# A change to a kernel

A Trainium2 kernel in raw Bass. Each change is traced through the code before it is run; then its result is given, and at the end why.

## The inputs

From the reference program:

~~~python
D_MODEL = 1024
BATCH = 1
SEQ = 256
DEPTH = 2
D_MIX = D_MODEL
HEAD_DIM = 64
RET_HEADS = 4
RET_WIDTH = RET_HEADS * HEAD_DIM
RET_CHUNK = 128
ROPE_BASE = 10000.0
NSA_HEADS = 8
NSA_KV_HEADS = 2
NSA_GROUP = NSA_HEADS // NSA_KV_HEADS
NSA_WIDTH = NSA_HEADS * HEAD_DIM
NSA_KV_WIDTH = NSA_KV_HEADS * HEAD_DIM
CMP_LEN = 32
CMP_STRIDE = 16
SEL_LEN = 64
N_SELECT = 16
WINDOW = 512
NSA_QBLOCK = 64
N_BRANCH = 3
FORCE_SCORE = 1.0e4
LRU_WIDTH = D_MIX - RET_WIDTH - NSA_WIDTH
LRU_BLOCKS = 4
LRU_BLOCK_DIM = LRU_WIDTH // LRU_BLOCKS
CONV_WIDTH = 4
LRU_C = 8.0
DEEPNORM_ALPHA = (2.0 * DEPTH) ** 0.25
DEEPNORM_BETA = (8.0 * DEPTH) ** -0.25
LN_EPS = 1e-5
IN_SIZES = (RET_WIDTH,) * 4 + (NSA_WIDTH,) + (NSA_KV_WIDTH,) * 6 + (NSA_WIDTH, NSA_HEADS * N_BRANCH, LRU_WIDTH, LRU_WIDTH)
D_IN = sum(IN_SIZES)
IN_SPLIT_POINTS = tuple(int(v) for v in np.cumsum(IN_SIZES)[:-1])
DEPTH_2 = 1
GRID_W = 64
CTX_LEN = 256
EPS = 1e-6
MLSTM_HEADS = 4
MLSTM_DH = 128
MLSTM_CHUNK = 128
def setup_inputs(seed=0):
    out = dict(first_inputs(seed))
    for name, value in second_inputs(seed + 1).items():
        if name != "x":
            out[name + "_2"] = value
    return out
def setup_inputs(seed=0):
    import zlib
    import numpy as np
    out = dict(_drawn_inputs(seed))
    spreads = {}
    factors = {'lru_b_a': 8.0,
     'lru_b_x': 8.0,
     'norm_mix_g_2': 3.138,
     'mlstm_norm_g_2': 16.994,
     'attn_q_norm_g_2': 8.0,
     'attn_k_norm_g_2': 8.0,
     'attn_sink_2': 8.0,
     'norm_ffn_g_2': 4.5}
    for name, (base, spread) in spreads.items():
        noise = np.random.default_rng([zlib.crc32(name.encode()), seed]).standard_normal(out[name].shape)
        drawn = base * np.exp(spread * noise) if base else spread * noise
        out[name] = __import__('jax').numpy.asarray(drawn.astype(out[name].dtype))
    for name, factor in factors.items():
        out[name] = (out[name] * factor).astype(out[name].dtype)
    return out
~~~

## The kernel

This version passes the check below. Parts that the changes do not touch are left out, as marked.

~~~python
import concourse.bass as bass
from concourse import mybir
from contextlib import ExitStack
import numpy as np
F32 = mybir.dt.float32
I32 = mybir.dt.int32
U32 = mybir.dt.uint32
ALU = mybir.AluOpType
ACT = mybir.ActivationFunctionType
AX = mybir.AxisListType
P = 128
D = 1024
KC = D // P
S = 256
TT = S // P
DEPTH = 2
HD = 64
# ... lines 18 to 25 left out
MH = 4
# ... lines 27 to 44 left out
C_ID = 0
# ... lines 46 to 51 left out
C_SINB = C_COSB + TT * HD
C_MM = C_SINB + TT * HD
# ... lines 54 to 59 left out
C_END = C_ONE + 1
# ... lines 61 to 64 left out
V_ADA = V_MG + 2
# ... lines 66 to 83 left out
    half = HD // 2
# ... lines 85 to 97 left out
    full = np.full((P, P), NEG)
# ... lines 99 to 114 left out
def view(ap, offset, dims):
    return bass.AP(ap.tensor, ap.offset + offset, [list(ap.ap[0])] + [list(d) for d in dims])
def every(ap, n, axis=1):
# ... lines 118 to 120 left out
def program(nc, a, out):
    ctx = ExitStack()
    sems = {}
    def sem(name):
        if name not in sems:
            sems[name] = ctx.enter_context(nc.semaphore(name))
        return sems[name]
    def sb(name, width, dt=F32):
        return ctx.enter_context(nc.sbuf_tensor(name, [P, width], dt))
    with ctx:
        const = sb("const", C_END)
# ... lines 132 to 134 left out
        hT_all = sb("hT", KC * 512)
# ... lines 136 to 138 left out
        def take_small(n):
            at = used["s"]
            used["s"] += n
            assert used["s"] <= SMALL
            return small[:, at:at + n]
# ... lines 144 to 167 left out
        ident = const[:, C_ID:C_ID + P]
        x3 = x[:, :].rearrange("p (t d) -> p t d", t=TT)
        hT = hT_all[:, :].rearrange("p (k s) -> p k s", k=KC)
# ... lines 171 to 205 left out
        cond = [take(D).rearrange("p (k c) -> p k c", k=4), hT[:, 0:4, 0:S]]
        cond_tmp = [probsT[:, j, :].rearrange("p (k c) -> p k c", k=4) for j in range(2)]
        sq_out = hT[:, 4:8, 0:S]
        used["a"] = 0
        mkT = take(MH * 512).rearrange("p (h s) -> p h s", h=MH)
        mv = take(4 * 512).rearrange("p (t c) -> p t c", t=4)
        akv = take(4 * 256).rearrange("p (t c) -> p t c", t=4)
# ... lines 213 to 219 left out
        rt_b = take(512)
        aq = take(TT * 512).rearrange("p (t c) -> p t c", t=TT)
        probs2 = take(3 * 512).rearrange("p (j c) -> p j c", j=3)
        probs2T = take(2 * 512).rearrange("p (j c) -> p j c", j=2)
        hl = take(TT * D).rearrange("p (t d) -> p t d", t=TT)
        mqT = take(MH * S).rearrange("p (h s) -> p h s", h=MH)
# ... lines 226 to 228 left out
        soft = hl
        softT = arena[:, 9 * D + TT * 512:9 * D + TT * 512 + 2 * D].rearrange("p (j c) -> p j c", j=2)
        aT = take(4 * S).rearrange("p (k s) -> p k s", k=4)
        norm_g = take(512)
        gates = take(8 * 512).rearrange("p (j c) -> p j c", j=8)
        rows_at = used["a"]
# ... lines 235 to 241 stand in the diff
        assert used["a"] <= ARENA
        used["a"] = 9 * D
        h2 = take(TT * D).rearrange("p (t d) -> p t d", t=TT)
        pqT = take(16 * S).rearrange("p (l s) -> p l s", l=16)
        score = take(TT * 16 * NKEY).rearrange("p (t l n) -> p t l n", t=TT, l=16)
        cand = take(TOPK * TOPK)
        hot, hot_b = rt_b[:, 0:TOPK * TOPK], rt_b[:, TOPK * TOPK:2 * TOPK * TOPK]
# ... lines 249 to 270 left out
        pair = ([arena[:, r * 2 * D:(r + 1) * 2 * D] for r in range(3)] + [take(2 * D) for _ in range(3)]
# ... lines 272 to 290 left out
        sub = hT[:, :, 0:S].rearrange("p k (j n) -> p k j n", j=2)
# ... lines 292 to 298 left out
        neg_max = take_small(6 * 2).rearrange("p (j b) -> p j b", j=6)
        sums = take_small(TT * 24).rearrange("p (t h b) -> p t h b", t=TT, h=8)
        gates3 = take_small(TT * 24).rearrange("p (t h b) -> p t h b", t=TT, h=8)
        coef = take_small(4).rearrange("p (g b) -> p g b", g=2)
        coef_c = take_small(8)
        cmax = take_small(8)
        sp4 = take_small(DEPTH * 2)
        hbias = take_small(DEPTH * 4)
        stat = take_small(16)
        stat2 = take_small(16)
        var = take_small(16)
        rstd = take_small(16)
        bn = take_small(12).rearrange("p (j c) -> p j c", j=2)
        mvar = take_small(2)
        half8 = const[:, C_NEGHALF:C_NEGHALF + 8]
        sink = take_small(8)
        negsink = take_small(8)
        qk_g = take_small(2 * HD).rearrange("p (j d) -> p j d", j=2)
        nmA = take_small(TT * 8).rearrange("p (t h) -> p t h", t=TT)
        den = take_small(TT * 8).rearrange("p (t h) -> p t h", t=TT)
# ... lines 319 to 327 stand in the diff
        wg2 = take_small(KC * 16).rearrange("p (k c) -> p k c", k=KC)
        modT = take_small(6 * KC * 2).rearrange("p (m k j) -> p m k j", m=6, k=KC)
        gate_tok = take_small(4 * 16).rearrange("p (t c) -> p t c", t=4)
        lam_a = take_small(4)
        lam_b = take_small(4)
        lam_c = take_small(4)
        lam_d = take_small(4)
        lam_e = take_small(4)
        lam_f = take_small(4)
        sumsq = take_small(8)
# ... lines 338 to 343 left out
        def full(eng, name):
            j = jobs[name]
            eng.wait_ge(bank_full[j.bank], j.nth + 1)
            return psum[j.bank]
        def free(ins, name):
            ins.then_inc(bank_free[jobs[name].bank], 1)
        def taken(eng, name):
            j = jobs[name]
            eng.wait_ge(bank_free[j.bank], j.nth + 1)
        w_full = [sem(f"w_full{s}") for s in range(NW)]
        def width(chunk):
            if chunk[0] == "w1" and chunk[2] == 4:
                return KC * 280
            if chunk[0] == "w2" and chunk[2] == 2:
# ... lines 358 to 370 left out
        def _(pe):
            def job(name, kind="rot"):
                n = count[kind]
                count[kind] += 1
                bank, nth = (n % NBANK, n // NBANK) if kind == "rot" else (NBANK + n % NACC, n // NACC)
                jobs[name] = Done(bank, nth)
                if nth:
                    pe.wait_ge(bank_free[bank], nth)
                return psum[bank]
            def finish(ins, name):
                ins.then_inc(bank_full[jobs[name].bank], 1)
# ... lines 382 to 385 left out
            def w_used(chunk, name):
                chunk_last[chunk] = name
# ... lines 388 to 421 left out
            def transposes(name, blocks):
                bank = job(name)
                for j, blk in enumerate(blocks):
                    rows_in = blk.ap[0][1]
                    cols = blk.ap[-1][1]
                    ins = pe.transpose(bank[0:cols, j * P:j * P + rows_in], blk, ident[0:rows_in, 0:rows_in])
                finish(ins, name)
# ... lines 429 to 705 left out
            def attn_scores(p):
                t, r = rounds[p]
                for g in range(2):
                    half = slice(g * HD, (g + 1) * HD)
                    bank = job(("as", 2 * p + g))
                    finish(pe.matmul(bank[:, :], aqT[half, r, t * P:(t + 1) * P], akT[half, :], start=True, stop=True),
# ... lines 712 to 716 left out
            def attn_values(p):
                t, r = rounds[p]
                if r == 0:
                    job(("ao", t), "acc")
                bank = psum[jobs[("ao", t)].bank]
                for g in range(2):
                    taken(pe, ("aT_", 2 * p + g))
                for s in range(4):
                    for g in range(2):
                        half = slice(g * HD, (g + 1) * HD)
                        ins = pe.matmul(bank[half, r * P:(r + 1) * P], akv[:, s, P + g * HD:P + (g + 1) * HD],
                                        softT[:, p % 2, g * 512 + s * P:g * 512 + (s + 1) * P], start=(s == 0), stop=(s == 3))
                if r == 3:
                    finish(ins, ("ao", t))
            def branch_gate(n):
                c, t, q = n // 4, (n // 2) % 2, n % 2
                w = weights(("w2", 0, 6 + c)).rearrange("p (k c) -> p k c", k=KC)
                project(("gate", n), [hlT[:, k, t * P:(t + 1) * P] for k in range(KC)], w[:, :, q * S:(q + 1) * S], S)
                if n % 4 == 3:
                    w_used(("w2", 0, 6 + c), ("gate", n))
            def branch(name, src, half, t):
# ... lines 738 to 743 stand in the diff
                attn_transposes(p)
                if p + 2 < len(rounds):
                    attn_scores(p + 2)
                if p:
                    attn_values(p - 1)
# ... lines 749 to 777 stand in the diff
                taken(pe, ("mT_", i))
                for s in range(4):
                    ins = pe.matmul(bank[:, h * P:(h + 1) * P], probs2T[:, i % 2, s * P:(s + 1) * P],
# ... lines 781 to 813 stand in the diff
                    transposes(("gT", t, half), [mrg[:, t, (4 * half + j) * P:(4 * half + j + 1) * P] for j in range(4)])
            def out_rows(half, t):
                w = weights(("wo2", 0, half)).rearrange("p (k c) -> p k c", k=KC)
                project(("wo2", half, t), [mrgT[:, k, t * P:(t + 1) * P] for k in range(KC)], w, 512)
                if t:
                    w_used(("wo2", 0, half), ("wo2", half, t))
            def key_scores(t, j):
                bank = job(("ps", t, j))
# ... lines 822 to 825 left out
                finish(ins, ("ps", t, j))
            def first_queries(t):
# ... lines 828 to 832 left out
                bank = job(("pq0", t))
                for b in range(4):
                    ins = project_t(bank, b * P, w, b * P, xT[:, :, t * P:(t + 1) * P], P)
                finish(ins, ("pq0", t))
                for half in range(2):
                    transposes(("h2", t, half), [xT[:, 4 * half + j, t * P:(t + 1) * P] for j in range(4)])
            def queries(c, b):
                w = weights(("pq", 0, c)).rearrange("p (k c) -> p k c", k=KC)
                finish(project_t(job(("pq", c, b)), 0, w, b * P, xT, S), ("pq", c, b))
                if b == 3:
                    w_used(("pq", 0, c), ("pq", c, b))
            def key_scores_of(t, c):
                for b in range(4):
# ... lines 846 to 851 stand in the diff
            merged_transposes(1)
            out_rows(1, 0)
            for half in range(2):
                taken(pe, ("gT", 1, half))
# ... lines 856 to 858 left out
            pe.wait_ge(sem("in_sk"), 16)
# ... lines 860 to 862 left out
            w_used(("pq", 0, 0), ("pq0", 1))
# ... lines 864 to 867 left out
            for t in range(TT):
                sums_of = [job(("pv", t, half), "acc") for half in range(2)]
                for n in range(EH * TOPK):
                    at = t * EH * TOPK + n
                    pe.wait_ge(sem("diag_ready"), at + 1)
                    for half in range(2):
                        ins = pe.matmul(sums_of[half][:, :], diag[:, at % NDIAG, :], v_row[slot_of[at]][:, half * 512:(half + 1) * 512],
                                        start=(n == 0), stop=(n == EH * TOPK - 1), skip_group_check=True)
                        if n == EH * TOPK - 1 and half == 0:
                            finish(ins, ("pv", t, 0))
# ... lines 878 to 887 left out
        def _(sp):
            sp.dma_start(ident, a["const"][:, C_ID:C_ID + P]).then_inc(sem("in_ident"), 16)
            for t in range(TT):
                sp.dma_start(x3[:, t, :], a["x"][t * P:(t + 1) * P, :]).then_inc(sem(f"in_x{t}"), 16)
            for chunk in chunks:
                s, nth = place[chunk]
                if nth:
                    last = chunks[chunks.index(chunk) - NW]
                    if last[0] == "ada":
                        sp.wait_ge(sem("ada_used"), last[2] + 1)
                    else:
                        full(sp, chunk_last[last])
                kind, L, c = chunk
                dst = slot(chunk)
                src = {"cmp": lambda: a["cmp"][L], "w1": lambda: a["w1b"][L] if c == 4 else a["w1"][L, c if c < 4 else c - 1],
# ... lines 903 to 905 left out
                       "br": lambda: a["br"][c], "wo2": lambda: a["wo2"][c], "pq": lambda: a["pq"][c]}[kind]()
                sp.dma_start(dst, src).then_inc(w_full[s], 16)
                if kind == "w1" and c == 3:
                    if L:
                        sp.wait_ge(sem("x_next"), TT * L)
                    for j, name in enumerate(("ln_g", "ln_b")):
                        sp.dma_start(ln_gb[:, j, :], a[name][L:L + 1, :].to_broadcast([P, D])).then_inc(sem("in_ln"), 16)
                    if L == DEPTH - 1:
                        sp.dma_start(hc_x, a["ctx"].rearrange("(t p) d -> p t d", p=P)).then_inc(sem("in_ctx"), 16)
                if chunk == ("w1", 0, 1):
                    sp.dma_start(par[:, :], a["par"]).then_inc(sem("in_const"), 16)
                    sp.dma_start(const[:, P:], a["const"][:, P:]).then_inc(sem("in_const"), 16)
                if chunk == ("w1", 0, 2):
                    sp.dma_start(wg2, a["wg2"]).then_inc(sem("in_small"), 16)
                    sp.dma_start(sink, a["sink"].to_broadcast([P, 8])).then_inc(sem("in_small"), 16)
                    sp.dma_start(qk_g[:, 0, :], a["q_g"].to_broadcast([P, HD])).then_inc(sem("in_small"), 16)
                    sp.dma_start(qk_g[:, 1, :], a["k_g"].to_broadcast([P, HD])).then_inc(sem("in_small"), 16)
# ... lines 923 to 930 stand in the diff
                    sp.dma_start(norm_g, a["norm_g"].to_broadcast([P, 512])).then_inc(sem("in_norm_g"), 16)
            for t in range(TT):
                sp.wait_ge(sem("result"), t + 1)
                sp.dma_start(out[t * P:(t + 1) * P, :], x3[:, t, :]).then_inc(sem("stored"), 16)
            sp.wait_ge(sem("stored"), 16 * TT)
        @block.scalar
        def _(act):
            def link(ins, name, counts={}):
                counts[name] = counts.get(name, 0) + 1
                ins.then_inc(sem(name), 1)
                act.wait_ge(sem(name), counts[name])
            def copy(dst, src, scale=1.0):
                return act.activation(dst, src, ACT.Copy, scale=scale)
# ... lines 944 to 946 left out
            def modulated(name, t, half, shift, j, at):
                bank = full(act, (name, t, half))
                for b in range(4):
                    k = 4 * half + b
                    ins = act.activation(hT[:, k, at + t * P:at + (t + 1) * P], bank[:, b * P:(b + 1) * P], ACT.Identity,
                                         scale=modT[:, shift + 1, k, j:j + 1], bias=modT[:, shift, k, j:j + 1])
                free(ins, (name, t, half))
            def gate_diagonal(m):
                if m == 0:
                    act.wait_ge(sem("ada_bias"), 3)
                for k in range(KC):
                    ins = copy(g_diag[:, k * P:(k + 1) * P], ident, modT[:, 3 * m + 2, k, 0:1])
# ... lines 959 to 977 left out
            def branch_gate(n):
                bank = full(act, ("gate", n))
                free(act.activation(gates[:, n // 2, (n % 2) * S:(n % 2 + 1) * S], bank[:, 0:S], ACT.Tanh, scale=0.5), ("gate", n))
            for L in range(DEPTH):
# ... lines 982 to 985 left out
                if L == 0:
                    act.wait_ge(sem("lam_abs"), 1)
                    act.activation(lam_c, lam_b, ACT.Exp, scale=-1.0).then_inc(sem("lam_exp"), 1)
                    act.wait_ge(sem("in_cond"), 32)
                    for j in range(2):
                        act.activation(cond_tmp[j], cond[j], ACT.Tanh, scale=0.5).then_inc(sem("cond_tanh"), 1)
                    act.wait_ge(sem("lru_pad"), 1)
                for t in range(TT):
                    bank = full(act, ("lxg", L, t))
                    copy(lru_x[:, :, 3 + t * P:3 + (t + 1) * P], bank[:, 0:2 * P].rearrange("p (b s) -> p b s", b=2))
                    act.activation(tanh_buf[:, 0, t * 2 * P:(t + 1) * 2 * P], bank[:, 2 * P:4 * P], ACT.Tanh,
                                   scale=0.5).then_inc(sem("lg_tanh"), 1)
# ... lines 998 to 1002 left out
                for name, dst, col in (("lr", lru_r, 0), ("li", lru_i, 2)):
                    bank = full(act, (name, L))
                    for b in range(2):
                        ins = act.activation(dst[:, b, :], bank[:, b * S:(b + 1) * S], ACT.Tanh, scale=0.5,
                                             bias=hbias[:, L * 4 + col + b:L * 4 + col + b + 1])
# ... lines 1008 to 1012 left out
                if L == DEPTH - 1:
                    act.wait_ge(sem("in_ctx"), 16)
                    for t in range(TT):
                        act.activation(sq_out, hc_x[:, t, :].rearrange("p (k c) -> p k c", k=4), ACT.Square,
                                       accum_out=sumsq[:, t:t + 1]).then_inc(sem("rms_sq"), 1)
# ... lines 1018 to 1024 left out
                act.activation(lru_a, lru_r, ACT.Exp).then_inc(sem("lru_a"), 1)
                act.activation(lru_t, lru_r, ACT.Tanh).then_inc(sem("lru_a"), 1)
                def value_gate(t):
# ... lines 1028 to 1031 left out
                    act.activation(tanh_buf[:, 1 - t, 0:S], bank[:, S:2 * S], ACT.Tanh, scale=0.5).then_inc(sem("rg_tanh"), 1)
# ... lines 1033 to 1036 left out
                for t in range(TT):
                    act.wait_ge(sem("cmp_sub"), TT * L + t + 1)
                    act.activation(cmp_s[:, t, :, :], cmp_s[:, t, :, :], ACT.Exp).then_inc(sem("cmp_probs"), 1)
# ... lines 1040 to 1042 left out
                def exps(p):
                    t, r = rounds[p]
                    nk = (t + 1) * P
                    for g in range(2):
# ... lines 1047 to 1049 left out
                        for b in range(2):
                            ins = act.activation(of_pair(probs, p, g)[:, b * nk:(b + 1) * nk], bank[:, b * nk:(b + 1) * nk],
                                                 ACT.Exp, bias=neg_max[:, i % 6, b:b + 1],
                                                 accum_out=sums[:, t, 4 * g + r, b + 1:b + 2])
                        free(ins, ("ns", L, i))
                def gate_tanh(piece):
                    bank = full(act, ("ng", L, piece))
                    taken(act, ("rvg", L, piece // 2))
                    act.activation(tanh_buf[:, 1 - piece // 2, (piece % 2) * S:(piece % 2 + 1) * S], bank[:, 0:S], ACT.Tanh,
                                   scale=0.5).then_inc(sem("ng_tanh"), 1)
# ... lines 1060 to 1094 left out
            for t in range(TT):
                act.wait_ge(sem("x_next"), TT * (DEPTH - 1) + t + 1)
                act.activation(hl[:, t, :], x3[:, t, :], ACT.Square, accum_out=sumsq[:, 2 + t:3 + t]).then_inc(sem("rms_sq"), 1)
# ... lines 1098 to 1115 left out
            act.activation(rt_a[0:8, :], rt_a[0:8, :], ACT.Exp, scale=-1.0).then_inc(sem("fgate_exp"), 1)
# ... lines 1117 to 1119 left out
            for tt in range(2, 4):
                bank = full(act, ("mv", tt))
                free(copy(mv[:, tt, :], bank[:, :]), ("mv", tt))
            for j in range(2):
                bank = full(act, ("mq", j))
                free(copy(mqT[:, 2 * j:2 * j + 2, :], bank[:, :].rearrange("p (b s) -> p b s", b=2)), ("mq", j))
# ... lines 1126 to 1130 left out
            bank = full(act, ("fc",))
            free(copy(fcol.rearrange("p d t c -> p (d t c)"), bank[:, 0:2 * TT * 8]), ("fc",))
            def attn_exp(p):
                t, r = rounds[p]
                for g in range(2):
# ... lines 1136 to 1138 left out
                    free(act.activation(soft[:, p % 2, g * 512:(g + 1) * 512], bank[:, :], ACT.Exp, bias=nmA[:, t, h:h + 1],
                                        accum_out=den[:, t, h:h + 1]), ("as", 2 * p + g))
                act.wait_ge(sem("sink_sub"), p + 1)
                e = 2 * (p % 4)
                act.activation(es[:, e:e + 2], es[:, e:e + 2], ACT.Exp).then_inc(sem("sink_exp"), 1)
            attn_exp(0)
            attn_exp(1)
            for p in range(len(rounds)):
                bank = full(act, ("aT_", 2 * p))
                free(copy(softT[:, p % 2, 0:512], bank[:, :]), ("aT_", 2 * p))
                if p + 2 < len(rounds):
                    attn_exp(p + 2)
# ... lines 1151 to 1170 stand in the diff
            for t in range(TT):
                bank = full(act, ("gT", t, 0))
                free(copy(mrgT[:, 0:4, t * P:(t + 1) * P], bank[:, :].rearrange("p (j s) -> p j s", j=4)), ("gT", t, 0))
            def x1_squares(t):
                act.wait_ge(sem("x1"), t + 1)
                act.activation(h2[:, t, :], x3[:, t, :], ACT.Square, accum_out=sumsq[:, t:t + 1]).then_inc(sem("rms_sq"), 1)
# ... lines 1177 to 1181 left out
            def choice_exp(head):
                act.wait_ge(sem("top_sub"), head + 1)
                s, e = (head % 2) * TOPK, (head % 2) * 4
                act.activation(bexp[:, s:s + TOPK], best[:, s:s + TOPK], ACT.Exp, bias=esum[:, e:e + 1],
                               accum_out=esum[:, e + 1:e + 2]).then_inc(sem("top_exp"), 1)
# ... lines 1187 to 1232 left out
        def _(dve):
            counts = {}
            def link(ins, name="dve_step"):
                counts[name] = counts.get(name, 0) + 1
                ins.then_inc(sem(name), 1)
                dve.wait_ge(sem(name), counts[name])
            def tt(o, p, q, op):
                return dve.tensor_tensor(o, p, q, op)
            def ts(o, p, s1, op0, s2=None, op1=None):
                if op1 is None:
                    return dve.tensor_scalar(o, p, s1, None, op0)
                return dve.tensor_scalar(o, p, s1, s2, op0, op1)
            def stt(o, p, s, q, op0, op1):
                return dve.scalar_tensor_tensor(o, p, s, q, op0, op1)
# ... lines 1247 to 1291 left out
            def add_bias(m0, m1):
                bias = par[:, V_ADA + m0 * KC:V_ADA + m1 * KC]
# ... lines 1294 to 1317 left out
            def rms_rows(dst, t, ss, squares):
                dve.wait_ge(sem("rms_sq"), squares)
# ... lines 1320 to 1322 left out
            for L in range(DEPTH):
# ... lines 1324 to 1428 left out
                def retention(t):
                    heads = y[:, t, 0:S].rearrange("p (h d) -> p h d", h=4)
                    centred = tmp_a[:, 0:S].rearrange("p (h d) -> p h d", h=4)
                    squares = tmp_b[:, 0:S].rearrange("p (h d) -> p h d", h=4)
# ... lines 1433 to 1562 left out
            for t in range(TT):
# ... lines 1564 to 1575 left out
                link(tt(rt_b.rearrange("p (n a d) -> p n a d", n=8, a=2),
                        q3.rearrange("p n (a d) -> p n a d", a=2)[:, :, ::-1, :],
                        every(sin.rearrange("p (a d) -> p a d", a=2), 8), ALU.mult))
                link(tt(aq[:, t, :].rearrange("p (r g d) -> p g r d", r=4, g=2),
                        rt_a.rearrange("p (g r d) -> p g r d", g=2, r=4),
                        rt_b.rearrange("p (g r d) -> p g r d", g=2, r=4), ALU.add), "aq")
            link(ts(negsink, sink, -1.0, ALU.mult))
            def attn_max(p):
                t, r = rounds[p]
                for g in range(2):
                    h = 4 * g + r
                    bank = full(dve, ("as", 2 * p + g))
                    edge, m = (slice(3 * P, 4 * P), C_TRIL) if t == 0 else (slice(2 * P, 3 * P), C_TRIU)
                    link(tt(bank[:, edge], bank[:, edge], const[:, m:m + P], ALU.add))
                    link(dve.tensor_reduce(stat[:, g:g + 1], bank[:, :], AX.X, ALU.max, negate=True))
                    link(tt(nmA[:, t, h:h + 1], stat[:, g:g + 1], negsink[:, h:h + 1], ALU.min), "attn_max")
                e = 2 * (p % 4)
                link(tt(es[:, e:e + 2], nmA[:, t, r:8:4], sink[:, r:8:4], ALU.add), "sink_sub")
            def attn_scale(p):
# ... lines 1595 to 1598 left out
                e = 2 * (p % 4)
                link(tt(es[:, e:e + 2], es[:, e:e + 2], den[:, t, r:8:4], ALU.add))
                link(dve.reciprocal(es[:, e:e + 2], es[:, e:e + 2]))
                both = soft[:, p % 2, :].rearrange("p (g k) -> p g k", g=2)
                link(tt(both, both, every(es[:, e:e + 2], 512, 2), ALU.mult), "attn_scaled")
# ... lines 1604 to 1609 stand in the diff
            for p in range(len(rounds)):
                bank = full(dve, ("aT_", 2 * p + 1))
                free(dve.tensor_copy(softT[:, p % 2, 512:1024], bank[:, :]), ("aT_", 2 * p + 1))
                if p + 1 < len(rounds):
                    attn_scale(p + 1)
                if p + 2 < len(rounds):
                    attn_max(p + 2)
# ... lines 1617 to 1667 stand in the diff
                free(tt(rt_a.rearrange("p (h d) -> p h d", h=MH), bank[:, :].rearrange("p (h d) -> p h d", h=MH),
                        every(rstd[:, 0:4], MD, 2), ALU.mult), ("mo", t))
                taken(dve, ("mo", t))
                link(stt(rt_a, rt_a, 0.5, norm_g, ALU.mult, ALU.mult))
                taken(dve, ("mog", t))
# ... lines 1673 to 1685 stand in the diff
            def out_rows(half, t):
                c = slice(half * 512, (half + 1) * 512)
                bank = full(dve, ("wo2", half, t))
                free(stt(rt_a, bank[:, :], 0.5, gate_mix[:, c], ALU.mult, ALU.mult), ("wo2", half, t))
# ... lines 1690 to 1695 stand in the diff
            rms_rows(h2, 0, sumsq[:, 0:1], 5)
            modulated("pT", 0, 1, 3, 0, S)
            out_rows(0, 1)
            def step(ins):
                ins.then_inc(sem("choose_step"), 1)
# ... lines 1701 to 1703 left out
            def choose(head, part):
                s, e = head % 2, (head % 2) * 4
                t, h = divmod(head, EH)
                top = best[:, s * TOPK:(s + 1) * TOPK]
                first, second = score[:, t, 2 * h, :], score[:, t, 2 * h + 1, :]
                a8, a16 = slice(0, 8), slice(8, TOPK)
                b8, b16 = slice(TOPK, TOPK + 8), slice(TOPK + 8, 2 * TOPK)
# ... lines 1711 to 1717 left out
                elif part == 1:
                    step(dve.max_index(topi[:, a8], tops[:, a8], first))
                    step(dve.match_replace(work_a, tops[:, a8], first, -3e38))
                elif part == 2:
                    step(dve.max_index(topi[:, b8], tops[:, b8], second))
                    step(dve.match_replace(work_b, tops[:, b8], second, -3e38))
                elif part == 3:
# ... lines 1725 to 1735 left out
                elif part == 7:
                    step(dve.match_replace(work, top[:, a8], cand, -3e38))
                    step(dve.max_index(bpos[:, a8], top[:, a8], cand))
                    ts(esum[:, e:e + 1], top[:, 0:1], -1.0, ALU.mult).then_inc(sem("top_neg"), 1)
# ... lines 1740 to 1761 left out
                else:
                    stt(idx[:, s * TOPK:(s + 1) * TOPK], sel1, float(NKEY), sel2, ALU.mult, ALU.add).then_inc(sem("idx_ready"), 1)
# ... lines 1764 to 1769 left out
            def weigh(head):
# ... lines 1771 to 1779 left out
                for r in range(TOPK):
# ... lines 1781 to 1784 left out
                    dve.tensor_tensor_reduce(out=u_row[slot_r], in0=u_row[slot_r], in1=h2[:, t, :], scale=1.0, scalar=0.0, op0=ALU.mult,
                                             op1=ALU.add, accum_out=dots[:, s * TOPK + r:s * TOPK + r + 1]).then_inc(sem("dots"), 1)
# ... lines 1787 to 1799 left out
                    stt(g_in[:, two], g_sq[:, two], GELU_C, hd, ALU.add, ALU.mult).then_inc(sem("gelu_in"), 1)
# ... lines 1801 to 1804 left out
                    stt(wcur[:, four], g_tanh[:, two], 1.0, g_dot[:, two], ALU.add, ALU.mult).then_inc(sem("w_ready"), 1)
# ... lines 1806 to 1830 left out
        def _(pool):
# ... lines 1832 to 1863 left out
def layout(i):
# ... lines 1865 to 1906 left out
    mq, mk, mv, mo, mg, aq, ak, av, gm, ga = [np.arange(p, q) for p, q in zip(at[:-1], at[1:])]
# ... lines 1908 to 1931 left out
~~~

## The check

Each version is built for the chip and then run in the instruction-level simulator with its race detector on. The run must end, and the outputs must be finite and agree with the reference within bounds. A version can fail by a data race, a semaphore race, a deadlock, NaN or inf, wrong values, a read of memory that it has not written, or a refusal by the build. The simulator fills memory that was never written with NaN and refuses most reads of bytes that still belong to an earlier tile.

## Change 1, to the kernel above

~~~diff
--- before.py
+++ after.py
@@ -235,7 +235,8 @@
         take(8 * 512)
         rows = [arena[0:8, rows_at + j * 512:rows_at + (j + 1) * 512] for j in range(8)]
         m_lat = aqT.rearrange("p r s -> p (r s)").rearrange("p (t c) -> p t c", t=TT)
-        dw = hl.rearrange("p t (j c) -> p (t j) c", j=2)
+        dw = [hT[:, 2 * j:2 * j + 2, 0:S] for j in range(4)], [hl[:, j // 2, (j % 2) * 512:(j % 2 + 1) * 512].rearrange(
+            "p (a c) -> p a c", a=2) for j in range(4)]
         mT = mkT[:, 0:2, :].rearrange("p a (b s) -> p (a b) s", b=2)
         mrg = arena[:, rows_at:rows_at + 2 * D].rearrange("p (t d) -> p t d", t=TT)
         mrgT = arena[:, rows_at + 2 * D:rows_at + 4 * D].rearrange("p (k s) -> p k s", k=KC)
@@ -319,9 +320,9 @@
         es = take_small(8)
         fcol = take_small(2 * TT * 8).rearrange("p (d t c) -> p d t c", d=2, t=TT)
         mu = take_small(4)
-        negmu = take_small(4)
-        flo_in = take_small(4)
-        flo_e = take_small(4)
+        negmu_of = [take_small(4) for _ in range(2)]
+        flo_in_of = [take_small(4) for _ in range(2)]
+        flo_e_of = [take_small(4) for _ in range(2)]
         mden = take_small(4)
         mabs = take_small(4)
         mrec = take_small(4)
@@ -738,6 +739,17 @@
                 wb = weights(("br", 0, half)).rearrange("p (k c) -> p k c", k=KC)
                 k0 = 0 if name == "bm" else 4
                 project((name, half, t), [src[:, k, t * P:(t + 1) * P] for k in range(4)], wb[:, k0:k0 + 4, :], 512)
+            def key_rows(h):
+                for d in range(2):
+                    c = d * 4 + h
+                    bank = job(("G", d, h))
+                    finish(pe.matmul(bank[:, :], ident[0:8, c:c + 1].to_broadcast([8, P]), rows[5 + d],
+                                     start=True, stop=True), ("G", d, h))
+            def mlstm_scores(h):
+                for t in range(TT):
+                    bank = job(("qk", h, t))
+                    finish(pe.matmul(bank[:, :], mqT[:, h, t * P:(t + 1) * P], mkT[:, h, :], start=True, stop=True),
+                           ("qk", h, t))
             attn_scores(0)
             attn_scores(1)
             for p in range(len(rounds)):
@@ -749,29 +761,33 @@
                 if 1 <= p < 7:
                     branch_gate(2 * p - 2)
                     branch_gate(2 * p - 1)
+                if p == 6:
+                    for n in range(4):
+                        taken(pe, ("mkc", n))
+                        taken(pe, ("mvc", 4 + n))
+                    for j in range(2):
+                        taken(pe, ("mkl", j))
+                        taken(pe, ("mv", 2 + j))
+                        taken(pe, ("mq", j))
+                    key_rows(0)
+                if p == 7:
+                    mlstm_scores(0)
+                    key_rows(1)
+            branch_gate(12)
             attn_values(len(rounds) - 1)
-            for n in range(4):
-                taken(pe, ("mkc", n))
-                taken(pe, ("mvc", 4 + n))
-            for j in range(2):
-                taken(pe, ("mkl", j))
-                taken(pe, ("mv", 2 + j))
-                taken(pe, ("mq", j))
-            def key_rows(h):
-                for d in range(2):
-                    c = d * 4 + h
-                    bank = job(("G", d, h))
-                    finish(pe.matmul(bank[:, :], ident[0:8, c:c + 1].to_broadcast([8, P]), rows[5 + d],
-                                     start=True, stop=True), ("G", d, h))
-            def mlstm_scores(h):
-                for t in range(TT):
-                    bank = job(("qk", h, t))
-                    finish(pe.matmul(bank[:, :], mqT[:, h, t * P:(t + 1) * P], mkT[:, h, :], start=True, stop=True),
-                           ("qk", h, t))
+            def between(n):
+                if n < 4:
+                    branch_gate(12 + n)
+                elif n < 8:
+                    if n == 4:
+                        for t in range(TT):
+                            taken(pe, ("ao", t))
+                    branch("ba", aT, (n - 4) // 2, n % 2)
+            def mlstm_transposes(i):
+                pe.wait_ge(sem("mlstm_s"), i + 1)
+                transposes(("mT_", i), [probs2[:, i % 2, j * P:(j + 1) * P] for j in range(4)])
             def mlstm_values(i):
                 h, t = mitems[i]
-                pe.wait_ge(sem("mlstm_s"), i + 1)
-                transposes(("mT_", i), [probs2[:, i % 2, j * P:(j + 1) * P] for j in range(4)])
                 if h == 0:
                     job(("mo", t), "acc")
                 bank = psum[jobs[("mo", t)].bank]
@@ -781,33 +797,27 @@
                                     mv[:, s, h * P:(h + 1) * P], start=(s == 0), stop=(s == 3))
                 if h == MH - 1:
                     finish(ins, ("mo", t))
-            key_rows(0)
-            mlstm_scores(0)
             for h in range(MH):
-                if h + 1 < MH:
-                    key_rows(h + 1)
                 for t in range(TT):
                     i = TT * h + t
-                    if i < 4:
-                        branch_gate(12 + i)
-                    else:
-                        if i == 4:
-                            taken(pe, ("ao", 0))
-                            taken(pe, ("ao", 1))
-                        branch("ba", aT, (i - 4) // 2, i % 2)
+                    mlstm_transposes(i)
+                    between(i + 1)
                     mlstm_values(i)
-                if h + 1 < MH:
-                    mlstm_scores(h + 1)
-            for t in range(TT):
+                    if t == 0 and h + 1 < MH:
+                        mlstm_scores(h + 1)
+                if h + 2 < MH:
+                    key_rows(h + 2)
+            def latent_transposes(t):
                 pe.wait_ge(sem("m_lat"), t + 1)
                 transposes(("mT", t), [m_lat[:, t, j * P:(j + 1) * P] for j in range(4)])
-            for t in range(TT):
-                taken(pe, ("mT", t))
-            for t in range(TT):
-                for half in range(2):
-                    branch("bm", mT, half, t)
-            for half in range(2):
-                w_used(("br", 0, half), ("bm", half, 1))
+            latent_transposes(0)
+            taken(pe, ("mT", 0))
+            branch("bm", mT, 0, 0)
+            branch("bm", mT, 1, 0)
+            latent_transposes(1)
+            taken(pe, ("mT", 1))
+            branch("bm", mT, 0, 1)
+            w_used(("br", 0, 0), ("bm", 0, 1))
             def merged_transposes(t):
                 for half in range(2):
                     pe.wait_ge(sem("mrg"), 2 * t + half + 1)
@@ -846,6 +856,8 @@
                     taken(pe, ("pq", c, b))
                 key_scores(t, c)
             merged_transposes(0)
+            branch("bm", mT, 1, 1)
+            w_used(("br", 0, 1), ("bm", 1, 1))
             for half in range(2):
                 taken(pe, ("gT", 0, half))
             out_rows(0, 0)
@@ -923,8 +935,8 @@
                     for j in range(2):
                         sp.dma_start(cond[j], a["cond"][j:j + 1, :].to_broadcast([P, D]).rearrange("p (k c) -> p k c", k=4)
                                      ).then_inc(sem("in_cond"), 16)
-                if chunk == ("br", 0, 0):
-                    full(sp, ("akv", 1))
+                if chunk == ("wo2", 0, 0):
+                    full(sp, ("mo", 1))
                     sp.dma_start(hT[:, :, 0:S], a["sk"].rearrange("p (k c) -> p k c", k=KC)).then_inc(sem("in_sk"), 16)
                 if chunk == ("w2", 0, 3):
                     sp.wait_ge(sem("x_next"), TT * DEPTH)
@@ -1151,20 +1163,30 @@
                 if 1 <= p < 7:
                     branch_gate(2 * p - 2)
                     branch_gate(2 * p - 1)
-            for h in range(MH):
+            def mlstm_weights(h):
                 act.wait_ge(sem("mlstm_mu"), h + 1)
                 for j in range(4):
-                    act.activation(dw[:, j, :], dw[:, j, :], ACT.Exp, bias=negmu[:, j:j + 1]).then_inc(sem("mlstm_w"), 1)
-                act.activation(flo_e, flo_in, ACT.Exp).then_inc(sem("mlstm_w"), 1)
+                    act.activation(dw[h % 2][j], dw[h % 2][j], ACT.Exp, bias=negmu_of[h % 2][:, j:j + 1]).then_inc(sem("mlstm_w"), 1)
+                act.activation(flo_e_of[h % 2], flo_in_of[h % 2], ACT.Exp).then_inc(sem("mlstm_w"), 1)
+            def squares(t):
+                bank = full(act, ("mo", t))
+                act.activation(dw[0][t], bank[:, :].rearrange("p (a c) -> p a c", a=2), ACT.Square).then_inc(sem("mlstm_sq"), 1)
+            mlstm_weights(0)
+            branch_gate(12)
+            for h in range(MH):
+                if h == 0:
+                    mlstm_weights(1)
                 for t in range(TT):
                     i = TT * h + t
-                    if i < 4:
-                        branch_gate(12 + i)
                     bank = full(act, ("mT_", i))
                     free(copy(probs2T[:, i % 2, :], bank[:, :]), ("mT_", i))
-            for t in range(TT):
-                bank = full(act, ("mo", t))
-                act.activation(dw[:, t, :], bank[:, :], ACT.Square).then_inc(sem("mlstm_sq"), 1)
+                    if i < 3:
+                        branch_gate(13 + i)
+                    if i == 6:
+                        squares(0)
+                if h + 2 < MH:
+                    mlstm_weights(h + 2)
+            squares(1)
             for t in range(TT):
                 bank = full(act, ("mT", t))
                 free(copy(mT[:, :, t * P:(t + 1) * P], bank[:, :].rearrange("p (j s) -> p j s", j=4)), ("mT", t))
@@ -1604,6 +1626,22 @@
             def attn_out(t):
                 bank = full(dve, ("ao", t))
                 free(dve.tensor_copy(aT[:, :, t * P:(t + 1) * P], bank[:, :].rearrange("p (r s) -> p r s", r=4)), ("ao", t))
+            def row_maxima(h):
+                negmu, flo_in = negmu_of[h % 2], flo_in_of[h % 2]
+                for d in range(2):
+                    bank = full(dve, ("G", d, h))
+                    for t in range(TT):
+                        m = C_MM + (d * TT + t) * 512
+                        j = d * TT + t
+                        ins = dve.tensor_tensor_reduce(out=dw[h % 2][j], in0=bank[:, :].rearrange("p (a c) -> p a c", a=2),
+                                                       in1=const[:, m:m + 512].rearrange("p (a c) -> p a c", a=2), scale=1.0,
+                                                       scalar=0.0, op0=ALU.add, op1=ALU.max, accum_out=mu[:, j:j + 1])
+                    free(ins, ("G", d, h))
+                    taken(dve, ("G", d, h))
+                link(ts(negmu, mu, -1.0, ALU.mult))
+                ft = view(fcol, h, [[TT * 8 + 4, 2], [8, TT]])
+                link(stt(flo_in.rearrange("p (d t) -> p d t", d=2), ft, -1.0, negmu.rearrange("p (d t) -> p d t", d=2),
+                         ALU.mult, ALU.add), "mlstm_mu")
             attn_max(0)
             attn_max(1)
             attn_scale(0)
@@ -1617,51 +1655,20 @@
                 modulation(8 + p // 2, (2 * (p % 2), 2 * (p % 2) + 1))
                 if p == 4:
                     attn_out(0)
+                if p == 6:
+                    taken(dve, ("fc",))
+                    row_maxima(0)
+            row_maxima(1)
             attn_out(1)
             add_bias(3, 5)
             gain(4, V_GFFN, "ffn_gain")
-            taken(dve, ("fc",))
-            for h in range(MH):
-                for d in range(2):
-                    bank = full(dve, ("G", d, h))
-                    for t in range(TT):
-                        m = C_MM + (d * TT + t) * 512
-                        j = d * TT + t
-                        ins = dve.tensor_tensor_reduce(out=dw[:, j, :], in0=bank[:, :], in1=const[:, m:m + 512], scale=1.0,
-                                                       scalar=0.0, op0=ALU.add, op1=ALU.max, accum_out=mu[:, j:j + 1])
-                    free(ins, ("G", d, h))
-                    taken(dve, ("G", d, h))
-                link(ts(negmu, mu, -1.0, ALU.mult))
-                ft = view(fcol, h, [[TT * 8 + 4, 2], [8, TT]])
-                link(stt(flo_in.rearrange("p (d t) -> p d t", d=2), ft, -1.0, negmu.rearrange("p (d t) -> p d t", d=2),
-                         ALU.mult, ALU.add), "mlstm_mu")
-                dve.wait_ge(sem("mlstm_w"), 5 * (h + 1))
-                for t in range(TT):
-                    bank = full(dve, ("qk", h, t))
-                    for d in range(2):
-                        j = d * TT + t
-                        ins = dve.tensor_tensor_reduce(out=dw[:, j, :], in0=bank[:, :], in1=dw[:, j, :], scale=1.0,
-                                                       scalar=0.0, op0=ALU.mult, op1=ALU.add, accum_out=mden[:, j:j + 1])
-                    free(ins, ("qk", h, t))
-                    taken(dve, ("qk", h, t))
-                link(stt(mabs, mden, -1.0, mden, ALU.mult, ALU.max))
-                link(tt(mabs, mabs, flo_e, ALU.max))
-                link(dve.reciprocal(mrec, mabs))
-                for t in range(TT):
-                    i = TT * h + t
-                    if i >= 2:
-                        full(dve, ("mT_", i - 2))
-                    link(ts(probs2[:, i % 2, :], dw[:, t, :], mrec[:, t:t + 1], ALU.mult))
-                    link(stt(probs2[:, i % 2, :], dw[:, TT + t, :], mrec[:, TT + t:TT + t + 1], probs2[:, i % 2, :],
-                             ALU.mult, ALU.add), "mlstm_s")
-                    if i >= 4:
-                        half = (i - 4) // 2
-                        bank = full(dve, ("ba", half, t))
-                        free(stt(mrg[:, t, half * 512:(half + 1) * 512], gates[:, half * 4 + 2 + t, :], 1.0, bank[:, :],
-                                 ALU.add, ALU.mult), ("ba", half, t))
-            for t in range(TT):
+            def split(ap):
+                return ap.rearrange("p (a c) -> p a c", a=2)
+            def latent(t):
                 dve.wait_ge(sem("mlstm_sq"), t + 1)
-                link(dve.tensor_reduce(stat[:, 0:4], dw[:, t, :].rearrange("p (h d) -> p h d", h=MH), AX.X, ALU.add))
+                for a in range(2):
+                    ins = dve.tensor_reduce(stat[:, 2 * a:2 * a + 2], dw[0][t][:, a, :].rearrange("p (h d) -> p h d", h=2), AX.X, ALU.add)
+                link(ins)
                 link(ts(var[:, 0:4], stat[:, 0:4], 1.0 / MD, ALU.mult, EPS_RMS, ALU.add))
                 inverse_root(4)
                 bank = full(dve, ("mo", t))
@@ -1673,13 +1680,48 @@
                 if t == 0:
                     dve.wait_ge(sem("in_norm_g"), 16)
                 link(stt(m_lat[:, t, :], mo_t[:, t, :], 1.0, rt_a, ALU.add, ALU.mult), "m_lat")
-            for t in range(TT):
-                for half in range(2):
-                    c = slice(half * 512, (half + 1) * 512)
-                    bank = full(dve, ("bm", half, t))
-                    free(stt(rt_b, gates[:, half * 4 + t, :], 1.0, bank[:, :], ALU.add, ALU.mult), ("bm", half, t))
-                    taken(dve, ("bm", half, t))
-                    link(tt(mrg[:, t, c], mrg[:, t, c], rt_b, ALU.add), "mrg")
+            def branch_a(n):
+                half, t = divmod(n, 2)
+                bank = full(dve, ("ba", half, t))
+                free(stt(mrg[:, t, half * 512:(half + 1) * 512], gates[:, half * 4 + 2 + t, :], 1.0, bank[:, :],
+                         ALU.add, ALU.mult), ("ba", half, t))
+            for h in range(MH):
+                w = dw[h % 2]
+                dve.wait_ge(sem("mlstm_w"), 5 * (h + 1))
+                for t in range(TT):
+                    bank = full(dve, ("qk", h, t))
+                    for d in range(2):
+                        j = d * TT + t
+                        ins = dve.tensor_tensor_reduce(out=w[j], in0=split(bank[:, :]), in1=w[j], scale=1.0,
+                                                       scalar=0.0, op0=ALU.mult, op1=ALU.add, accum_out=mden[:, j:j + 1])
+                    free(ins, ("qk", h, t))
+                    taken(dve, ("qk", h, t))
+                link(stt(mabs, mden, -1.0, mden, ALU.mult, ALU.max))
+                link(tt(mabs, mabs, flo_e_of[h % 2], ALU.max))
+                link(dve.reciprocal(mrec, mabs))
+                for t in range(TT):
+                    i = TT * h + t
+                    if i >= 2:
+                        full(dve, ("mT_", i - 2))
+                    link(ts(split(probs2[:, i % 2, :]), w[t], mrec[:, t:t + 1], ALU.mult))
+                    link(stt(split(probs2[:, i % 2, :]), w[TT + t], mrec[:, TT + t:TT + t + 1], split(probs2[:, i % 2, :]),
+                             ALU.mult, ALU.add), "mlstm_s")
+                    if i in (4, 5, 6):
+                        branch_a(i - 4)
+                if h + 2 < MH:
+                    row_maxima(h + 2)
+            latent(0)
+            branch_a(3)
+            latent(1)
+            def merge(half, t):
+                c = slice(half * 512, (half + 1) * 512)
+                bank = full(dve, ("bm", half, t))
+                free(stt(rt_b, gates[:, half * 4 + t, :], 1.0, bank[:, :], ALU.add, ALU.mult), ("bm", half, t))
+                taken(dve, ("bm", half, t))
+                link(tt(mrg[:, t, c], mrg[:, t, c], rt_b, ALU.add), "mrg")
+            merge(0, 0)
+            merge(1, 0)
+            merge(0, 1)
             def merged(t):
                 bank = full(dve, ("gT", t, 1))
                 free(dve.tensor_copy(mrgT[:, 4:8, t * P:(t + 1) * P], bank[:, :].rearrange("p (j s) -> p j s", j=4)), ("gT", t, 1))
@@ -1690,6 +1732,7 @@
                 taken(dve, ("wo2", half, t))
                 link(tt(x3[:, t, c], x3[:, t, c], rt_a, ALU.add), "x1" if half else "dve_step")
             merged(0)
+            merge(1, 1)
             out_rows(0, 0)
             merged(1)
             out_rows(1, 0)
~~~

### Trace

1. The hunks, in order:
   - `dw` becomes two lists. `dw[0][j] = hT[:, 2j:2j+2, 0:S]` and `dw[1][j]` is a 512-column piece of `hl`.
   - `negmu`, `flo_in` and `flo_e` are doubled, which adds 12 floats to `small`.
   - PE gets `key_rows` and `mlstm_scores` earlier, and new placing of gates, `ba`, score, latent and `bm` jobs.
   - The last `bm` (1,1) follows `merged_transposes(0)`.
   - SP moves the `sk` load from chunk `("br",0,0)` after `("akv",1)` to chunk `("wo2",0,0)` after `("mo",1)`. It still writes `hT[:, :, 0:S]`.
   - ACT gets `mlstm_weights(h)` and `squares(t)` into `dw[0][t]`.
   - DVE gets `row_maxima`, `latent`, `branch_a` and `merge`.

2. Shapes. `dw[0][j]` is [128,2,256], 512 elements, and the bank is viewed as `(a c)` with a=2, so sizes match. Each DVE reduce has one PSUM input and one SBUF input, so it has at most one PSUM tensor. The Trainium skill's PSUM page allows that. In `latent`, each half [128,256] as h=2 gives two sums, into `stat` 0:2 and 2:4. The link sits on the second of two instructions on DVE, whose queue that page calls strict FIFO. The `small` growth is 48 bytes; SMALL is in left-out lines.

3. Is `hT[:, :, 0:S]` idle when `row_maxima(0)` first writes it at p=6? Its old readers are the context projections on PE. PE issues `key_rows(0)` after `taken(pe, ("mkc", n))` and `taken(pe, ("mvc", 4 + n))`, and DVE writes only after `full(dve, ("G", 0, 0))`. The old code let the `sk` DMA overwrite these same columns after `("akv",1)` was full, while gates 12 to 15 could still read `hlT`, so `hlT` is elsewhere. That closes.

4. Is `hl` idle for `dw[1]`? `soft = hl`. `row_maxima(1)` follows the p loop, whose last trip waits `full(dve, ("aT_", 15))`, after the PE transposes that read `soft`. Those PE reads are finished, so the write is safe. `softT` overlaps `probs2` (9D+1024 on). The first `probs2` write comes after `attn_out(1)`, whose `full(dve, ("ao", 1))` follows `attn_values(7)`.

5. Weights by hand.
   - h=0: `row_maxima(0)` raises `mlstm_mu` to 1. ACT makes 5 increments, so `mlstm_w` is 5.
   - h=1: `mlstm_mu` 2 comes from `row_maxima(1)` before the h loop, and ACT reaches 10.
   - After DVE's h=0, `row_maxima(2)` refills `dw[0]`, on the engine that read it. ACT's `mlstm_weights(2)` waits for 3.
   - After h=1, `row_maxima(3)` gives 4. ACT ends at 20, equal to `5 * (h + 1)` at h=3.

   `mlstm_w` has one incrementing engine, so no foreign increment can satisfy a wait.

6. Could PE and DVE wait on each other? At i=0 PE waits `mlstm_s` 1, then transposes, then gate 13, then values. Next come `mlstm_scores(1)` at t=0 and `key_rows(2)` after t=1. DVE's h=0 needs only `qk` 0, which PE issued at p=7. `row_maxima(2)` needs G(2), which PE issues after i=1, needing `mlstm_s` 2, already raised. `branch_a(0)` at i=4 matches `between(4)`, issued at i=3. `branch_a(3)` follows `latent(0)`, and `between(7)` at i=6 issues its bank. No cycle is seen in these waits. NBANK is not printed, so bank rotation cannot be counted.

7. The end of PE. `merge(0,0)` and `merge(1,0)` raise `mrg` to 2, which `merged_transposes(0)` needs. `bm` (1,1) follows, and `merge(1,1)` raises `mrg` to 4 for `merged_transposes(1)`. `merged(0)` needs only the gT banks of t=0. The order fits. `mrgT` overwrites `rows` 4 to 7, but the last `key_rows(3)` was issued at h=1 and its banks were read by then.

8. The moved DMA. After the h=3 values, what still uses `hT[:, :, 0:S]`? `squares(0)` at ACT i=6 writes `dw[0][0]`, which is `hT[:, 0:2, 0:S]`. `squares(1)` writes `dw[0][1]`, which is `hT[:, 2:4, 0:S]`, after `bank = full(act, ("mo", t))`. DVE `latent(0)` and `latent(1)` read both after `mlstm_sq` 1 and 2. Previously the squares lay in `hl`.

9. What holds SP back? The printed wait is `full(sp, ("mo", 1))`. That is `bank_full`, raised by PE's last value matmul at i=7. The same increment releases ACT's `squares(1)`. So the DMA `sp.dma_start(hT[:, :, 0:S], a["sk"]...)` and the ACT write into `hT[:, 2:4, 0:S]` start from one event, and neither waits for the other. `latent(1)`'s reads come later still, and nothing in this branch of SP awaits `mlstm_sq` or `m_lat`.

10. Does any other SP wait order it? Before chunk `("wo2",0,0)` SP waits `full(sp, chunk_last[last])` for the chunk NW places earlier. If that were `("br",0,0)`, the last job would be `("bm",0,1)`, which follows `m_lat` 2 and so both latents; the race would be closed. NW and the list are left out. But in that case the added wait on `("mo",1)` would be redundant. If the chunk were a `w2` gate chunk, its last gate is at most 15, issued at i=2, and no protection follows.

11. Consequence under the gate-chunk case: besides the overlap, `sk` values could enter the sum of squares, or the squares could spoil `sub`. The race detector would meet the unordered accesses before outputs are compared.

12. Weighing. The dataflow of weights, maxima and merges holds in the printed lines. The one fault found is the `sk` load against `squares(1)` and `latent`, sharing `hT[:, 0:4, 0:S]`, with only the matmul's completion as a gate. It rests on the slot wait not already covering `bm` (0,1), which the explicit `mo` wait suggests. A data race is the forecast; the remaining doubt is the unseen NW.

Verdict before the run: it fails with a data race (chance of passing: 17 in 100).

### Result

The version failed with a data race.

~~~text
RaceCondition: Single-core race (core 0)
WRITE(hT) without proper synchronization with prior op READ(hT) which is DVE instruction #745, but this WRITE is only synchronized with DVE instructions through #744. The current op is SDMA packets on HWDGE queue of SP (qSPDynamicHW) engines 0,1,2,3,4,5,6,7,8,9,10,11,12,13,14,15 (#64 on engine 0).
Prior Instruction I-6848 : DVE TensorReduce wait:S[mlstm_sq]>=1 out=[dt.float32@small_set+140:[[900, 128], [1, 2]]] in=[dt.float32@hT_set:[[4096, 128], [128, 2], [1, 128]]] op=AluOpType.add axis=AxisListType.X 
Current Instruction I-3795 :  SP DMACopy wait:S[bank_full7]>=4 out=[dt.float32@hT_set:[[4096, 128], [512, 8], [1, 256]]] in=[dt.float32@sk_in_set:[[256, 1024], [1, 1], [1, 256]]] queue=qSPDynamicHW mode=Copy oob_is_err=True cce_op=AluOpType.bypass single_packet=False ant_dge_precooked=False  update:S[in_sk]+=16
~~~

## Trying a fix

Steps 8 and 9 found this. The current `SP DMACopy` holds only `bank_full7>=4`, the `("mo", 1)` wait; DVE read #745, waiting `mlstm_sq>=1`, is `latent(0)`'s first reduce, one past #744. SP must wait for both latents: `m_lat` 2 follows every `dw[0]` access.

~~~diff
--- before.py
+++ after.py
@@ -937,5 +937,5 @@
                                      ).then_inc(sem("in_cond"), 16)
                 if chunk == ("wo2", 0, 0):
-                    full(sp, ("mo", 1))
+                    sp.wait_ge(sem("m_lat"), TT)
                     sp.dma_start(hT[:, :, 0:S], a["sk"].rearrange("p (k c) -> p k c", k=KC)).then_inc(sem("in_sk"), 16)
                 if chunk == ("w2", 0, 3):
~~~

The second `m_lat` increment follows both latents' reductions on DVE, which themselves wait for both `squares`, so the load is ordered after every use of `dw[0]`. It also implies `("mo", 1)`. No deadlock is seen: PE issues the last `ba` before `("mo", 1)`, and `latent(1)` needs nothing later from PE. The doubt left is the unprinted chunk order, and a fault further on, in the late `bm` (1,1), that the race hid. Chance of passing: 83 in 100.

The patched version passed the check.

The run confirms that holding the `sk` load until `m_lat` 2 closes the race, and the check meets no second fault behind it; the patched version was not run on a chip. It is a cure, and keeps every other line of the change. The wait reaches a little past the last read of `dw[0]`, to the end of `latent(1)`, and the later chunks on SP's queue stand behind it too.

## Why change 1 failed

The rule, from the Trainium skill, is that the engines run in parallel and synchronise only through semaphores, so a DMA issued from SP is ordered after the accesses of ACT and DVE only by a wait in front of it. A matmul's completion orders a load after the work that this matmul waited for, and not after the engines that read its result. Before the change `dw` lay entirely in `hl`, so the squares never shared bytes with the load into `hT[:, :, 0:S]`.

On a chip the load could replace squares before they are summed, or `squares(1)` could overwrite loaded `sk`; not run.

The trace in hindsight. The forecast was right. Steps 8 and 9 decided it. The message names the read in `latent(0)`, where step 9 stressed `squares(1)`; step 12 covers both. Step 10 left open whether SP's slot wait, set by the unprinted NW and chunk list, already followed `("bm", 0, 1)`; the limit of DVE #744 settles that it does not. Step 3's placing of `hlT` and of the old readers of `hT`, and step 4's address of `probs2`, rest on left-out lines.

To carry over. When scratch is moved into a buffer that a DMA later refills, list every read and write of that scratch before the refill and check that the waits in front of the DMA follow all of them, directly or through other waits.
